# A change to a kernel

A Trainium2 kernel in raw Bass. Each change is traced through the code before it is run; then its result is given, and at the end why.

## The inputs

From the reference program:

~~~python
D_MODEL = 2048
BATCH = 1
SEQ = 512
DEPTH = 2
N_MIXERS = 4
MIX_WIDTH = D_MODEL
GROUP_WIDTH = MIX_WIDTH // N_MIXERS
HEAD_DIM = 128
N_HEADS = GROUP_WIDTH // HEAD_DIM
GLA_DK = HEAD_DIM // 2
GLA_DV = HEAD_DIM
GLA_RANK = 16
GLA_GATE_NORM = 16.0
GLA_CHUNK = 64
SWA_KV_HEADS = N_HEADS // 2
SWA_WINDOW = 128
DIFF_DQK = HEAD_DIM // 2
DIFF_BLOCK = 128
GDN_CONV = 4
GDN_CHUNK = 64
NORM_EPS = 1e-6
PROJ_SIZES = (
    N_HEADS * GLA_DK, N_HEADS * GLA_DK, N_HEADS * GLA_DV, GLA_RANK, GROUP_WIDTH,
    N_HEADS * HEAD_DIM, SWA_KV_HEADS * HEAD_DIM, SWA_KV_HEADS * HEAD_DIM, GROUP_WIDTH,
    N_HEADS * 2 * DIFF_DQK, N_HEADS * 2 * DIFF_DQK, N_HEADS * HEAD_DIM, GROUP_WIDTH,
    3 * GROUP_WIDTH, N_HEADS, N_HEADS, GROUP_WIDTH,
)
PROJ_WIDTH = 7192
kernel_name = "hybrid_parallel_heads_gla_swa_diff_gdn"
_drawn_inputs = setup_inputs
def setup_inputs(seed: int = 0) -> dict:
    key = jax.random.key(seed)
    ks = jax.random.split(key, 20)
    f32 = jnp.float32
    nrm = lambda k, shape: jax.random.normal(k, shape, f32)
    dt = jnp.exp(jax.random.uniform(ks[17], (DEPTH, N_HEADS), f32) * (math.log(0.1) - math.log(0.001)) + math.log(0.001))
    return {
        'x': nrm(ks[0], (BATCH, SEQ, D_MODEL)),
        'norm_g': 1.0 + 0.02 * nrm(ks[1], (DEPTH, D_MODEL)),
        'w_in': nrm(ks[2], (DEPTH, D_MODEL, PROJ_WIDTH)) * D_MODEL ** -0.5,
        'w_out': nrm(ks[3], (DEPTH, MIX_WIDTH, D_MODEL)) * MIX_WIDTH ** -0.5,
        'gla_w_lr2': nrm(ks[4], (DEPTH, GLA_RANK, N_HEADS * GLA_DK)) * GLA_RANK ** -0.5,
        'gla_b_lr2': 0.1 * nrm(ks[5], (DEPTH, N_HEADS * GLA_DK)),
        'gla_norm_g': 1.0 + 0.02 * nrm(ks[6], (DEPTH, GLA_DV)),
        'swa_q_norm_g': 1.0 + 0.02 * nrm(ks[7], (DEPTH, HEAD_DIM)),
        'swa_k_norm_g': 1.0 + 0.02 * nrm(ks[8], (DEPTH, HEAD_DIM)),
        'swa_sinks': nrm(ks[9], (DEPTH, N_HEADS)),
        'diff_q_norm_g': 1.0 + 0.02 * nrm(ks[10], (DEPTH, DIFF_DQK)),
        'diff_k_norm_g': 1.0 + 0.02 * nrm(ks[11], (DEPTH, DIFF_DQK)),
        'diff_lambda': 0.1 * nrm(ks[12], (DEPTH, 4, DIFF_DQK)),
        'diff_subln_g': 1.0 + 0.02 * nrm(ks[13], (DEPTH, HEAD_DIM)),
        'gdn_conv_w': nrm(ks[14], (DEPTH, GDN_CONV, 3 * GROUP_WIDTH)) * GDN_CONV ** -0.5,
        'gdn_A_log': jnp.log(jax.random.uniform(ks[15], (DEPTH, N_HEADS), f32, 1.0, 16.0)),
        'gdn_dt_bias': dt + jnp.log(-jnp.expm1(-dt)),
        'gdn_norm_g': 1.0 + 0.02 * nrm(ks[16], (DEPTH, HEAD_DIM)),
    }
def setup_inputs(seed=0):
    import zlib
    import numpy as np
    out = dict(_drawn_inputs(seed))
    spreads = {}
    factors = {'gla_b_lr2': 3.2,
     'gla_norm_g': 6.782,
     'swa_q_norm_g': 8.0,
     'swa_k_norm_g': 8.0,
     'diff_q_norm_g': 8.0,
     'diff_k_norm_g': 8.0,
     'diff_lambda': 4.35,
     'diff_subln_g': 8.0,
     'gdn_norm_g': 7.168,
     'swa_sinks': 64.0}
    for name, (base, spread) in spreads.items():
        noise = np.random.default_rng([zlib.crc32(name.encode()), seed]).standard_normal(out[name].shape)
        drawn = base * np.exp(spread * noise) if base else spread * noise
        out[name] = __import__('jax').numpy.asarray(drawn.astype(out[name].dtype))
    for name, factor in factors.items():
        out[name] = (out[name] * factor).astype(out[name].dtype)
    return out
~~~

## The kernel

This version passes the check below. Parts that the changes do not touch are left out, as marked.

~~~python
import math
from contextlib import ExitStack
import concourse.bass as bass
import numpy as np
from concourse import mybir
F32 = mybir.dt.float32
F32R = mybir.dt.float32r
U8 = mybir.dt.uint8
ALU = mybir.AluOpType
ACT = mybir.ActivationFunctionType
AX = mybir.AxisListType
P = 128
DEPTH, SEQ, D_MODEL = 2, 512, 2048
TILES = SEQ // P
KT = D_MODEL // P
GW = 512
HEADS, HD, DK = 4, 128, 64
# ... lines 18 to 25 left out
CHUNKS = ["dq", "dk", "dv", "dz", "bz", "az", "aq", "av", "bq", "bkv", "cq", "ck", "cv", "cz"]
GATES = ("dz", "az", "bz", "cz")
OUT_GROUPS = [3, 0, 1, 2]
IN_KTS = len(CHUNKS) * KT
OUT_KTS = TILES * 3 * HEADS
LAST_KTS = TILES * HEADS
LAYER_KTS = IN_KTS + OUT_KTS + LAST_KTS
# ... lines 33 to 50 left out
    def __init__(self, sem, steps, before=0):
        self.sem, self.steps, self.before = sem, steps, before
# ... lines 53 to 68 left out
T = range(TILES)
# ... lines 70 to 115 left out
def swa_pe():
    out = []
    for t in T:
# ... lines 119 to 127 left out
def dif_pe():
    out = []
    for t in reversed(T):
# ... lines 131 to 135 left out
def dif_act():
    out = []
    for t in reversed(T):
# ... lines 139 to 146 left out
def dif_dve():
    out = []
    for t in reversed(T):
# ... lines 150 to 161 left out
def hybrid_trunk(nc, x, wstream, wsmall, pcol, prow, wlr, cf, masks, out):
    ctx = ExitStack()
    with ctx:
# ... lines 165 to 206 left out
        upto, after, upto_all, after_all = (cf_sb[:, 128 * i:128 * i + 128] for i in range(1, 5))
# ... lines 208 to 296 left out
        X_DVE = Steps(sem("x_dve"), [s for n in T for s in [f"lo{4*n+i}" for i in range(4)] + [f"pair{n}"] +
# ... lines 298 to 311 left out
        A_PE = Steps(sem("gla_pe"), names("", T, GLA_PE))
        A_ACT = Steps(sem("gla_act"), names("", T, GLA_ACT))
        A_DVE = Steps(sem("gla_dve"), ["zero_s", "zero_a", "upto", "after"] + names("", T, GLA_DVE))
        B_PE = Steps(sem("swa_pe"), swa_pe())
        B_ACT = Steps(sem("swa_act"), names("", T, SWA_ACT))
        B_DVE = Steps(sem("swa_dve"), names("", T, SWA_DVE))
        R_PE = Steps(sem("prep_pe"), names("", T, PREP_PE))
        R_ACT = Steps(sem("prep_act"), names("", T, PREP_ACT))
        N_ACT = Steps(sem("norm_act"), names("", T, NORM_ACT))
        N_DVE = Steps(sem("norm_dve"), names("", T, NORM_DVE))
        back = list(reversed(T))
# ... lines 323 to 400 left out
        def _(pe):
# ... lines 402 to 407 left out
            def project(l, q, kt0, kts, act_kt, turned=False, ahead=None, mixer=None, stages=1, skip=0,
                        spread=1.0, last_of=True):
                slots_n, given = int(spread * 2 * (kts - skip)), 0
                for k in range(kts):
                    if ahead:
                        ahead(k)
                    n = l * LAYER_KTS + kt0 + k
                    hi, lo = w_hi[:, n // 2 % HI, n % 2], w_lo[:, n % RING]
                    pe.wait_ge(w_ready, l * LAYER_KTS + (kt0 + k + 1))
                    for b in range(4):
                        if k == 0:
                            pe.wait_ge(acc_free, acc_free_value(l, q, b))
                        c = slice(b * P, b * P + P)
                        a = act_kt + k
                        if turned:
                            terms = [(hi[:, c], actT_hi[:, a]), (hi[:, c], actT_lo[:, a]), (lo[:, c], actT_hi[:, a])]
                        else:
                            terms = [(actT_hi[:, a, c], hi), (actT_hi[:, a, c], lo), (actT_lo[:, a, c], hi)]
                        for i, (lhsT, rhs) in enumerate(terms):
                            last = nc.tensor.matmul(acc[b][:, :], lhsT, rhs, start=(k == 0 and i == 0),
                                                    stop=(k == kts - 1 and i == 2))
                        if b == 3:
                            last.then_inc(kt_done, 1)
                        elif k == kts - 1:
                            last.then_inc(acc_ready, 1)
                        if mixer and b % 2 and k >= skip:
                            n = 2 * (k - skip) + b // 2 + 1
                            while given * slots_n < n * stages and given < stages:
                                next(mixer, None)
                                given += 1
                assert not mixer or given == stages
                if mixer and last_of:
                    for _ in mixer:
                        pass
# ... lines 442 to 669 left out
                pe.wait_ge(R_ACT.sem, R_ACT.at(l, f"{t}.kT"))
                for i in range(2):
                    pe.wait_ge(B_ACT.sem, B_ACT.at(l, f"{t}.p{2*i+1}"))
                    for h in (2 * i, 2 * i + 1):
                        for m in range(n):
                            last = nc.tensor.transpose(mix[i][:, 256 * (h % 2) + P * m:256 * (h % 2) + P * m + P],
                                                       W["SB"][:, h, P * m:P * m + P], ident)
                    last.then_inc(B_PE.sem, B_PE.one(f"{t}.pt{i}"))
                yield
                yield
                if t == TILES - 1:
                    values(t)
            def dif(l, t):
                n = t + 1
                qT, kT, v = (slot(SLOT[c]) for c in ("cq", "ck", "cv"))
                def scores(h):
                    if h:
                        pe.wait_ge(C_DVE.sem, C_DVE.at(l, f"{t}.b{h-1}1"))
                    elif t < TILES - 1:
                        pe.wait_ge(C_DVE.sem, C_DVE.at(l, f"{t+1}.b{HEADS-1}1"))
                    else:
                        pe.wait_ge(S_DVE.sem, S_DVE.at(l, f"ylo{3*HEADS-1}"))
                    for m in range(2):
                        r = slice(DK * m, DK * m + DK)
                        last = nc.tensor.matmul(mix[m][:, 0:P * n], qT[r, t, HD * h:HD * h + HD],
                                                kT[r, 0:n, HD * h:HD * h + HD], start=True, stop=True)
                    last.then_inc(C_PE.sem, C_PE.one(f"{t}.s{h}"))
                def turn(h):
                    pe.wait_ge(C_DVE.sem, C_DVE.at(l, f"{t}.w{h}"))
                    if h:
                        pe.wait_ge(C_ACT.sem, C_ACT.at(l, f"{t}.wT{h-1}"))
                    for j in range(n):
                        last = nc.tensor.transpose(mh[2][:, j], Z["S"][h % 2][0][:, P * j:P * j + P], ident)
                    last.then_inc(C_PE.sem, C_PE.one(f"{t}.t{h}"))
                def values(h):
                    pe.wait_ge(C_ACT.sem, C_ACT.at(l, f"{t}.wT{h}"))
                    if h == 0 and t < TILES - 1:
                        pe.wait_ge(C_DVE.sem, C_DVE.at(l, f"{t+1}.os"))
                    for j in range(n):
                        last = nc.tensor.matmul(mh[3][:, h], Z["WT"][h % 2][:, j], v[:, j, HD * h:HD * h + HD],
                                                start=(j == 0), stop=(j == n - 1))
                    last.then_inc(C_PE.sem, C_PE.one(f"{t}.v{h}"))
                def pair_scores(g):
                    if g:
                        pe.wait_ge(C_DVE.sem, C_DVE.at(l, f"{t}.b11"))
                    else:
                        pe.wait_ge(C_DVE.sem, C_DVE.at(l, f"{t+1}.b{HEADS-1}1"))
                    for h in (2 * g, 2 * g + 1):
                        for m in range(2):
                            r = slice(DK * m, DK * m + DK)
                            last = nc.tensor.matmul(mix[m][:, 256 * (h % 2):256 * (h % 2) + P * n],
                                                    qT[r, t, HD * h:HD * h + HD], kT[r, 0:n, HD * h:HD * h + HD],
                                                    start=True, stop=True)
                    last.then_inc(C_PE.sem, C_PE.one(f"{t}.s{g}"))
                def pair_turn(g):
                    pe.wait_ge(C_DVE.sem, C_DVE.at(l, f"{t}.w{2*g+1}"))
                    if g:
                        pe.wait_ge(C_ACT.sem, C_ACT.at(l, f"{t}.wT0"))
                    for i in range(2):
                        for j in range(n):
                            last = nc.tensor.transpose(mh[2][:, n * i + j],
                                                       Z["S"][g][0][:, 256 * i + P * j:256 * i + P * j + P], ident)
                    last.then_inc(C_PE.sem, C_PE.one(f"{t}.t{g}"))
                def pair_values(g):
                    pe.wait_ge(C_ACT.sem, C_ACT.at(l, f"{t}.wT{g}"))
                    if g == 0:
                        pe.wait_ge(C_DVE.sem, C_DVE.at(l, f"{t+1}.os"))
                    for i in range(2):
                        h = 2 * g + i
                        for j in range(n):
                            last = nc.tensor.matmul(mh[3][:, h], Z["WT"][g][:, n * i + j], v[:, j, HD * h:HD * h + HD],
                                                    start=(j == 0), stop=(j == n - 1))
                    last.then_inc(C_PE.sem, C_PE.one(f"{t}.v{g}"))
                if t < TWO_HEADS:
                    pair_scores(0)
                    yield
                    pair_scores(1)
                    yield
                    yield
                    for g in range(2):
# ... lines 750 to 756 stand in the diff
                scores(1)
# ... lines 758 to 769 stand in the diff
                    pe.wait_ge(consts_in, 16)
                pe.wait_ge(X_DVE.sem, X_DVE.at(l, "g3"))
                for t in T:
                    nc.tensor.matmul(mix[2][:, t:t + 1], sumsq[:, t * P:t * P + P], ones[:, 0:1],
                                     start=True, stop=True)
                nc.tensor.matmul(mix[1][:, :], ones, sumsq, start=True, stop=True) \
                    .then_inc(S_PE.sem, S_PE.one("rsum"))
            def turn_y(l, k):
                src = slot(SLOT[("dz", "az", "bz", "cz")[k // 4]])
                if k == 0:
                    pe.wait_ge(B_DVE.sem, B_DVE.at(l, f"{TILES-1}.y3"))
                    pe.wait_ge(R_ACT.sem, R_ACT.at(l, f"{TILES-1}.kT"))
                elif k == 3 * HEADS:
                    pe.wait_ge(C_DVE.sem, C_DVE.at(l, "0.y3"))
                elif k >= 4:
                    pe.wait_ge(S_DVE.sem, S_DVE.at(l, f"ylo{k-4}"))
                for t in T:
                    last = nc.tensor.transpose(mh[k % 4][:, t], src[:, t, (k % 4) * P:(k % 4) * P + P], ident)
                last.then_inc(S_PE.sem, S_PE.one(f"yT{k}"))
            for l in range(DEPTH):
                def h_ready(k, l=l):
                    pe.wait_ge(X_DVE.sem, X_DVE.at(l, f"lo{k}"))
                    if k == KT - 1:
                        x_sums(l)
                project(l, 0, 0, KT, 0, turned=True, ahead=h_ready)
                pe.wait_ge(ws_ready, l + 2)
                if l == 0:
                    pe.wait_ge(ones_done, 1)
                for k in range(0, KT, 4):
                    for i in range(4):
                        rows = slice(SM * i, SM * i + SM)
                        last = nc.tensor.matmul(mix[0][rows, :], ws[:, (k + i) * SM:(k + i) * SM + SM], xT[:, k + i],
                                                start=(k == 0), stop=(k + 4 == KT))
                last.then_inc(S_PE.sem, S_PE.one("small"))
                def gates_ready(k, l=l):
                    if k == 4:
                        pe.wait_ge(S_DVE.sem, S_DVE.at(l, "smT"))
                        pe.wait_ge(S_ACT.sem, S_ACT.at(l, "rrow"))
                        for t in T:
                            last = nc.tensor.matmul(mix[1][:, 2 * HEADS * t:2 * HEADS * t + 2 * HEADS],
                                                    smT[0:SMALL_ROWS, t * P:t * P + P], pick, start=True, stop=True)
                        last.then_inc(S_PE.sem, S_PE.one("ba"))
                project(l, 1, KT, KT, 0, turned=True, ahead=gates_ready)
                project(l, 2, 2 * KT, KT, 0, turned=True)
                def decay_ready(k, l=l):
                    if k == 2:
                        pe.wait_ge(S_DVE.sem, S_DVE.at(l, "gA"))
                        gl = glog[:, :, :].rearrange("p t h -> p (t h)")
                        for i, w in enumerate((upto_all, after_all, ones)):
                            last = nc.tensor.matmul(mix[3][:, 16 * i:16 * i + 16], w, gl, start=True, stop=True)
                        last.then_inc(S_PE.sem, S_PE.one("dec"))
                delta = gdn(l)
                project(l, 3, 3 * KT, KT, 0, ahead=decay_ready, mixer=delta, stages=GDN_STAGES["dz"], skip=8,
                        last_of=False)
                for t in T:
                    project(l, 4 + t, (4 + t) * KT, KT, 0, mixer=delta, stages=GDN_STAGES[CHUNKS[4 + t]],
                            last_of=t == TILES - 1)
                for t in T:
                    project(l, 8 + t, (8 + t) * KT, KT, 0, mixer=gla(l, t), stages=6, skip=1, spread=0.75)
                for i in range(2):
                    def both(l=l, i=i):
                        for t in (2 * i, 2 * i + 1):
                            yield from swa(l, t)
                    def y_first(k, l=l):
                        if k == KT - 1:
                            for m in range(4):
# ... lines 836 to 841 stand in the diff
                            for m in (2 * k - 8, 2 * k - 7):
                                turn_y(l, m)
                        if n == 0:
                            pe.wait_ge(S_DVE.sem, S_DVE.at(l, f"ylo{k}"))
# ... lines 846 to 853 stand in the diff
                            pe.wait_ge(S_DVE.sem, S_DVE.at(l, f"ylo{12+k}"))
                    project(l, 18 + n, IN_KTS + OUT_KTS + 4 * n, 4, 12, turned=True, ahead=c_ready)
        @block.scalar
        def _(act):
            act.sem_inc(acc_free, 4)
            act.sem_inc(xout, 1)
            def take_out(l, c, banks=range(4)):
                q = CHUNKS.index(c)
                for b in banks:
                    wait_acc(act, l, q, b, q * KT + KT - 1)
                    r = (xr_half if c in GATES else xr)[:, l, b:b + 1]
                    nc.scalar.activation(slot(SLOT[c])[:, b], acc[b][:, :], ACT.Copy, scale=r) \
                        .then_inc(acc_free, 1)
            def rms(l, St, t, ln, r, src, dst, scale, ready):
                ready()
                nc.scalar.activation(dst, src, ACT.Ln, bias=eps_t[:, :], scale=scale).then_inc(St.sem, St.one(ln))
                act.wait_ge(St.sem, St.at(l, ln))
                nc.scalar.activation(dst, dst, ACT.Exp, scale=-0.5).then_inc(St.sem, St.one(r))
            def x_high(l, k):
                if l:
                    n, b = k // 4, k % 4
                    act.wait_ge(acc_free, acc_free_after(l - 1, 18 + n, b))
                    if k >= 12:
                        act.wait_ge(kt_done, kt_value(l - 1, LAYER_KTS - 1))
                elif k in [p.start for p in X_PIECES]:
                    act.wait_ge(xin[[p.start for p in X_PIECES].index(k)], 16)
                nc.scalar.activation(actT_hi[:, k], xT[:, k], ACT.Copy, scale=pcv(l, PC["norm"] + k)) \
                    .then_inc(X_ACT.sem, X_ACT.one(f"hi{k}"))
            def x_square(l, k):
                if k >= 8 and k % 4 == 0:
                    act.wait_ge(X_DVE.sem, X_DVE.at(l, f"g{k//4-2}"))
                nc.scalar.activation(sq[:, k % 8], xT[:, k], ACT.Square).then_inc(X_ACT.sem, X_ACT.one(f"sq{k}"))
            def x_split(l, k):
                x_high(l, k)
                x_square(l, k)
            def x_scale(l):
                s = lambda step: (S_ACT.sem, S_ACT.one(step))
                act.wait_ge(S_PE.sem, S_PE.at(l, "rsum"))
                nc.scalar.activation(rrow, mix[1][:, :], ACT.Ln, bias=eps_t[:, :], scale=1.0 / D_MODEL) \
                    .then_inc(*s("lnr"))
                nc.scalar.activation(xr[:, l], mix[2][:, 0:TILES], ACT.Ln, bias=eps_t[:, :], scale=1.0 / D_MODEL) \
                    .then_inc(*s("lnx"))
                act.wait_ge(S_ACT.sem, S_ACT.at(l, "lnr"))
                nc.scalar.activation(rrow, rrow, ACT.Exp, scale=-0.5).then_inc(*s("rrow"))
                act.wait_ge(S_ACT.sem, S_ACT.at(l, "lnx"))
                nc.scalar.activation(xr[:, l], xr[:, l], ACT.Exp, scale=-0.5).then_inc(*s("xr"))
                act.wait_ge(S_ACT.sem, S_ACT.at(l, "xr"))
                nc.scalar.activation(xr_half[:, l], xr[:, l], ACT.Copy, scale=0.5).then_inc(*s("half"))
                act.wait_ge(S_ACT.sem, S_ACT.at(l, "half"))
            act.dma_start(pcol_all[:, :, :], pcol.rearrange("l p n -> p l n")).then_inc(norm_in, 16)
            act.wait_ge(zeros_done, 1)
            nc.scalar.activation(stat[:, 95:96], zeros[:, :], ACT.Copy)
            act.wait_ge(norm_in, 16)
            def w_hi_first(g):
                act.wait_ge(raw_in[g % RAW], g // RAW * 16 + 16)
                if g >= HI:
                    act.wait_ge(kt_done, RING + 2 * (g - HI) + 2)
                for k in range(2):
                    nc.scalar.activation(w_hi[:, g % HI, k], w_raw[:, g % RAW, k], ACT.Copy).then_inc(hi_made, 1)
            for k in range(KT):
                if k == 0:
                    x_high(0, 0)
                if k % 2 == 0:
                    w_hi_first(k // 2)
                if k:
                    x_high(0, k)
                x_square(0, k)
                if k == 3:
                    for l in range(DEPTH):
                        act.dma_start(prow_all[:, l], prow[l, 0:12].partition_broadcast(P)).then_inc(params_in, 16)
                        act.dma_start(slot(3)[:, 2 + l, 0:NPR], prow[l].partition_broadcast(P)).then_inc(params_in, 16)
                if k == 7:
                    act.dma_start(cf_sb[:, :], cf).then_inc(consts_in, 16)
                if k == KT - 1:
                    act.dma_start(slot(3).rearrange("p a b -> p (a b)")[:, 0:masks_n], masks).then_inc(masks_in, 16)
            for l in range(DEPTH):
                if l == 0:
                    act.wait_ge(lam_steps, 2 * DEPTH)
                    nc.scalar.activation(stat[:, 32:32 + 2 * DEPTH], stat[:, 0:2 * DEPTH], ACT.Exp) \
                        .then_inc(lam_act, 1)
# ... lines 934 to 1034 left out
                for t in T:
# ... lines 1036 to 1087 left out
                for t in T:
# ... lines 1089 to 1107 left out
                    for i, c in enumerate(("q", "k")):
                        w(R_PE, c)
                        g = PC[f"g{c}_c"]
                        nc.scalar.activation(slot(SLOT["c" + c])[:, t], mix[i][:, :], ACT.Copy,
                                             scale=pcv(l, g)).then_inc(R_ACT.sem, R_ACT.one(f"{t}.{c}T"))
# ... lines 1113 to 1122 left out
                def y_hi(k):
                    if k < 12:
                        act.wait_ge(kt_done, kt_value(l, IN_KTS - KT + k))
# ... lines 1126 to 1185 left out
                for n in T:
# ... lines 1187 to 1198 left out
        def _(dve):
# ... lines 1200 to 1234 left out
            def x_group(l, n):
# ... lines 1236 to 1244 left out
                dve.tensor_tensor(sq[:, a:a + 2], sq[:, a:a + 2], sq[:, a + 2:a + 4], ALU.add).then_inc(*s("pair"))
                dve.wait_ge(X_DVE.sem, X_DVE.at(l, f"pair{n}"))
                if n:
                    dve.tensor_tensor(sq[:, a], sq[:, a], sq[:, a + 1], ALU.add).then_inc(*s("four"))
                    dve.wait_ge(X_DVE.sem, X_DVE.at(l, f"four{n}"))
                    dve.tensor_tensor(sumsq, sumsq, sq[:, a], ALU.add).then_inc(*s("g"))
                else:
                    dve.tensor_tensor(sumsq, sq[:, a], sq[:, a + 1], ALU.add).then_inc(*s("g"))
            def gate(St, l, t, Zs, tmp):
# ... lines 1254 to 1256 left out
                dve.scalar_tensor_tensor(Zs, tmp, 1.0, Zs, ALU.add, ALU.mult).then_inc(St.sem, St.one(f"{t}.g3"))
# ... lines 1258 to 1261 left out
            for l in range(DEPTH):
# ... lines 1263 to 1278 left out
                def taps(c, b):
# ... lines 1280 to 1285 left out
                    for i, prev in ((2, "t3"), (1, "t2"), (0, "t1")):
                        dve.wait_ge(CONV_DVE.sem, CONV_DVE.at(l, f"{c}{b}{prev}"))
                        d = 3 - i
                        dve.scalar_tensor_tensor(dst[:, d:], src[:, 0:SEQ - d], tap[i], dst[:, d:],
                                                 ALU.mult, ALU.add).then_inc(CONV_DVE.sem, CONV_DVE.one(f"{c}{b}t{i}"))
# ... lines 1291 to 1293 left out
                def silu(c, b):
                    dst = slot(CONV[c])[:, b]
                    dve.wait_ge(CONV_ACT.sem, CONV_ACT.at(l, f"{c}{b}"))
                    dve.scalar_tensor_tensor(dst, general[:, b % 2], 1.0, dst, ALU.add, ALU.mult) \
                        .then_inc(CONV_DVE.sem, CONV_DVE.one(f"{c}{b}mul"))
                def conv(c):
                    for b in T:
# ... lines 1301 to 1306 left out
                dve.tensor_scalar(beta[:, :, :], beta[:, :, :], 1.0, None, ALU.add).then_inc(*si("b1"))
# ... lines 1308 to 1312 left out
                dve.tensor_tensor(av, av, prow_all[:, l, PR["dtb"]:PR["dtb"] + 4].unsqueeze(1)
                                  .broadcast_to([P, TILES, HEADS]), ALU.add).then_inc(*si("av"))
# ... lines 1315 to 1318 left out
                dve.scalar_tensor_tensor(glog[:, :, :], av, 0.0, t16, ALU.max, ALU.add).then_inc(*si("sp"))
# ... lines 1320 to 1339 left out
                def gdn_mean(t):
# ... lines 1341 to 1344 left out
                    dve.scalar_tensor_tensor(G["mo"], G["redo"], 1.0 / HD, G["cq"], ALU.mult, ALU.add) \
# ... lines 1346 to 1353 left out
                def sums_of(t):
# ... lines 1355 to 1360 left out
                    dve.tensor_scalar(G["cq"], G["ss"][:, 0:4], EPS, EPS * HD, ALU.add, ALU.mult) \
# ... lines 1362 to 1394 left out
                def new_state(t):
                    gw(D_PE, f"{t}.s")
                    if t:
                        for h in H:
                            dve.scalar_tensor_tensor(U["S"][:, h], U["S"][:, h], decs[:, 2, t, h:h + 1], mh[1][:, h],
                                                     ALU.mult, ALU.add).then_inc(*gi(f"{t}.{('s0', 's1', 's2', 's')[h]}"))
                    else:
                        dve.tensor_copy(U["S"], mh[1]).then_inc(*gi(f"{t}.s"))
                def outputs(t):
                    gw(D_PE, f"{t}.o")
                    if t:
                        gw(D_DVE, f"{t}.qs")
                        dve.tensor_tensor(U["QS"][t % 2], mh[0], U["QS"][t % 2], ALU.add).then_inc(*gi(f"{t}.o"))
                    else:
                        dve.tensor_copy(U["QS"][0], mh[0]).then_inc(*gi(f"{t}.o"))
                for u in TWOS:
# ... lines 1411 to 1416 left out
                    dve.tensor_tensor(X2_cols, ident[:, 0:CH].unsqueeze(1).broadcast_to([P, 8, CH]),
                                      ident[:, CH:P].unsqueeze(1).broadcast_to([P, 8, CH]), ALU.add) \
# ... lines 1419 to 1425 left out
                    for lv in range(1, LEVELS + 1):
# ... lines 1427 to 1439 left out
                        elif u == 0 and lv < 2 + TILES:
# ... lines 1441 to 1466 left out
                for t in T:
# ... lines 1468 to 1492 left out
                    for j in range(2):
                        if j:
                            w(A_DVE, "s01")
                        for p in range(2):
                            dve.scalar_tensor_tensor(V["S"][:, (2 * t + j + 1) % 3, p], V["S"][:, (2 * t + j) % 3, p],
                                                     V["DECT"][:, 2 * p + j:2 * p + j + 1], mh[j][:, p],
                                                     ALU.mult, ALU.add).then_inc(*s(f"s{j}{p}"))
# ... lines 1500 to 1527 left out
                for t in T:
# ... lines 1529 to 1531 left out
                    for h in H:
                        w(B_PE, f"s{h//2}")
                        dve.scalar_tensor_tensor(W["SB"][:, h, 0:n], win[:, 256 - n:256], -SLOPES_B[h],
                                                 mix[2 + h // 2][:, 256 * (h % 2):256 * (h % 2) + n],
                                                 ALU.mult, ALU.add).then_inc(*s(f"b{h}"))
# ... lines 1537 to 1543 left out
                    dve.tensor_tensor(sd, sb2, prow_all[:, l, PR["sink"]:PR["sink"] + 4], ALU.add).then_inc(*s("es"))
# ... lines 1545 to 1549 left out
                    dve.tensor_tensor(se, sc, sd, ALU.add).then_inc(*s("den"))
# ... lines 1551 to 1566 left out
                        .then_inc(*si(f"ylo{k}"))
                def add(q, n, last_kt):
                    for b in range(4):
                        wait_acc(dve, l, q, b, last_kt)
                        xs = xT[:, 4 * n + b]
                        dve.tensor_tensor(xs, acc[b][:, :], xs, ALU.add).then_inc(acc_free, 1)
                for k in range(12):
                    y_lo(k)
                def dif_sum(t):
                    dve.wait_ge(C_ACT.sem, C_ACT.at(l, f"{t}.sqo"))
                    dve.reduce_sum(ss[:, 0:4], Z["SQO"], AX.X).then_inc(C_DVE.sem, C_DVE.one(f"{t}.redo"))
                def dif_out(t):
                    gz = slot(SLOT["cz"])[:, t].rearrange("p (h c) -> p h c", h=HEADS)
                    dve.wait_ge(C_ACT.sem, C_ACT.at(l, f"{t}.ro"))
                    dve.wait_ge(C_DVE.sem, C_DVE.at(l, f"{t}.os"))
                    for h in H:
                        dve.scalar_tensor_tensor(gz[:, h], Z["OS"][:, h], stat[:, 44 + h:45 + h], gz[:, h],
                                                 ALU.mult, ALU.mult).then_inc(C_DVE.sem, C_DVE.one(f"{t}.y{h}"))
                for t in back:
                    w = lambda st, s, t=t: dve.wait_ge(st.sem, st.at(l, f"{t}.{s}"))
                    s = lambda step, t=t: (C_DVE.sem, C_DVE.one(f"{t}.{step}"))
                    n = P * (t + 1)
                    def pair_max(g):
                        w(C_PE, f"s{g}")
                        for i in range(2):
                            h = 2 * g + i
                            for m in range(2):
                                dve.scalar_tensor_tensor(Z["S"][g][m][:, 256 * i:256 * i + n],
                                                         dist[:, 384 - P * t:384 - P * t + n], -SLOPES_C[h],
                                                         mix[m][:, 256 * i:256 * i + n], ALU.mult, ALU.add) \
                                    .then_inc(*s(f"b{h}{m}"))
                        w(C_DVE, f"b{2*g+1}1")
                        both = slot(3)[:, 2 * g:2 * g + 2].rearrange("p m (i c) -> p m i c", i=2)[:, :, :, 0:n]
                        dve.tensor_reduce(stat[:, 32 + 4 * g:36 + 4 * g].rearrange("p (i m) -> p m i", m=2), both, AX.X,
                                          ALU.max, negate=True).then_inc(*s(f"m{g}"))
                    def pair_weights(g):
                        w(C_ACT, f"p{2*g+1}1")
                        r = stat[:, 16 + 4 * g:20 + 4 * g]
                        dve.reciprocal(r, cden[:, 4 * g:4 * g + 4]).then_inc(*s(f"r{g}"))
                        w(C_DVE, f"r{g}")
                        dve.scalar_tensor_tensor(stat[:, 24 + 2 * g:26 + 2 * g], r[:, 1::2], neg_lam[:, l:l + 1],
                                                 cden[:, 4 * g:4 * g + 4:2], ALU.mult, ALU.mult).then_inc(*s(f"c{g}"))
                        w(C_DVE, f"c{g}")
                        for i in range(2):
                            h, c = 2 * g + i, slice(256 * i, 256 * i + n)
                            dve.scalar_tensor_tensor(Z["S"][g][0][:, c], Z["S"][g][1][:, c], stat[:, 24 + h:25 + h],
                                                     Z["S"][g][0][:, c], ALU.mult, ALU.add).then_inc(*s(f"w{h}"))
                    if t < TWO_HEADS:
                        pair_max(0)
                        dif_sum(t + 1)
                        pair_max(1)
                        pair_weights(0)
                        dif_out(t + 1)
                        pair_weights(1)
                    for h in H if t >= TWO_HEADS else ():
                        S = Z["S"][h % 2]
                        w(C_PE, f"s{h}")
                        if h >= 2:
                            w(C_PE, f"t{h-2}")
                        for m in range(2):
                            dve.scalar_tensor_tensor(S[m][:, 0:n], dist[:, 384 - P * t:384 - P * t + n], -SLOPES_C[h],
                                                     mix[m][:, 0:n], ALU.mult, ALU.add).then_inc(*s(f"b{h}{m}"))
                        for m in range(2):
                            w(C_DVE, f"b{h}{m}")
                            dve.tensor_reduce(stat[:, 32 + 2 * h + m:33 + 2 * h + m], S[m][:, 0:n], AX.X, ALU.max,
                                              negate=True).then_inc(*s(f"m{h}{m}"))
                        if t < TILES - 1 and h < 2:
                            (dif_sum, dif_out)[h](t + 1)
                        w(C_ACT, f"p{h}1")
                        dve.reciprocal(stat[:, 16 + 2 * h:18 + 2 * h], cden[:, 2 * h:2 * h + 2]) \
                            .then_inc(*s(f"r{h}"))
                        w(C_DVE, f"r{h}")
                        dve.scalar_tensor_tensor(stat[:, 24 + h:25 + h], stat[:, 17 + 2 * h:18 + 2 * h],
                                                 cden[:, 2 * h:2 * h + 1], neg_lam[:, l:l + 1], ALU.mult, ALU.mult) \
                            .then_inc(*s(f"c{h}"))
                        w(C_DVE, f"c{h}")
                        dve.scalar_tensor_tensor(S[0][:, 0:n], S[1][:, 0:n], stat[:, 24 + h:25 + h], S[0][:, 0:n],
                                                 ALU.mult, ALU.add).then_inc(*s(f"w{h}"))
                    gz = slot(SLOT["cz"])[:, t].rearrange("p (h c) -> p h c", h=HEADS)
                    gate(C_DVE, l, t, gz, Z["GATE"])
# ... lines 1647 to 1652 stand in the diff
                        dif_sum(0)
# ... lines 1654 to 1660 stand in the diff
                    if l + 1 < DEPTH and n:
                        x_group(l + 1, n - 1)
def constants():
    s, c = np.arange(P)[:, None], np.arange(P)[None, :]
    same = (s // CH) == (c // CH)
    f = [s == c, same & (s <= c), same & (s > c), s <= c, s > c]
    f = [a.astype(np.float32) for a in f]
    d = s + P - np.arange(2 * P)[None, :]
    f.append(np.where((d >= 0) & (d < P), d, BIG).astype(np.float32))
    d = s + 3 * P - np.arange(7 * P)[None, :]
    f.append(np.where(d >= 0, d, BIG).astype(np.float32))
    f.append(np.ones((P, P), np.float32))
    f.append((s // CH == c[:, 0:2]).astype(np.float32))
    f.append((s % SM == RANK + c[:, 0:2 * HEADS]).astype(np.float32))
    u = []
    r, e = s % CH, c % CH
    for lv in range(LEVELS):
        b = 2 ** lv
        u.append(((r // (2 * b)) == (e // (2 * b))) & ((r // b) % 2 == 1) & ((e // b) % 2 == 0))
    return np.concatenate(f, 1), np.concatenate(u, 1).astype(np.float32)
def kernel(**inputs):
    import concourse.bacc as bacc
    from concourse.bass_utils import run_bass_kernel_spmd
    a = {k: np.asarray(v) for k, v in inputs.items()}
    L = DEPTH
    win = a["w_in"].reshape(L, KT, P, -1)
    parts = [win[..., OFF[c]:OFF[c] + GW] for c in CHUNKS]
    wo = a["w_out"].reshape(L, 4, HEADS, P, D_MODEL)[:, OUT_GROUPS].reshape(L, KT, P, D_MODEL)
    parts += [wo[:, 0:12, :, n * GW:n * GW + GW] for n in range(TILES)]
    parts += [wo[:, 12:16, :, n * GW:n * GW + GW] for n in range(TILES)]
    ws = np.concatenate(parts, 1).reshape(L, PAIRS, 2, P, GW).transpose(0, 1, 3, 2, 4)
    wstream = np.ascontiguousarray(ws).reshape(L * PAIRS, P, 2 * GW)
    sm = np.concatenate([win[..., OFF["alr"]:OFF["alr"] + RANK], win[..., OFF["dbeta"]:OFF["dbeta"] + 2 * HEADS]], -1)
    wsmall = np.zeros((L, P, KT, SM), np.float32)
    wsmall[..., 0:NSM] = sm.transpose(0, 2, 1, 3)
    wsmall = wsmall.reshape(L, P, KT * SM)
    pcol = np.zeros((L, P, NPC), np.float32)
    pcol[:, :, 0:KT] = a["norm_g"].reshape(L, KT, P).transpose(0, 2, 1)
    pcol[:, :, 16:20] = a["gdn_norm_g"][:, :, None]
    pcol[:, :, 20:24] = a["gla_norm_g"][:, :, None]
    pcol[:, :, 24:28] = 1.0
    pcol[:, :, 28:32] = a["diff_subln_g"][:, :, None]
    pcol[:, :, PC["gq_b"]] = a["swa_q_norm_g"]
    pcol[:, :, PC["gk_b"]] = a["swa_k_norm_g"]
    for i in range(2):
        pcol[:, DK * i:DK * i + DK, PC["gq_c"]] = a["diff_q_norm_g"]
        pcol[:, DK * i:DK * i + DK, PC["gk_c"]] = a["diff_k_norm_g"]
    pcol[:, :, PC["conv"]:] = a["gdn_conv_w"].reshape(L, 4, 12, P).transpose(0, 3, 2, 1).reshape(L, P, 48)
    prow = np.zeros((L, NPR), np.float32)
    prow[:, 0:4] = a["swa_sinks"]
    prow[:, 4:8] = a["gdn_A_log"]
    prow[:, 8:12] = a["gdn_dt_bias"]
    prow[:, 12:12 + 4 * DK] = a["diff_lambda"].reshape(L, 4 * DK)
    init = [0.8 - 0.6 * math.exp(-0.3 * l) for l in range(L)]
    prow[:, PR["linit"]] = init
    prow[:, PR["one_less"]] = [1.0 - i for i in init]
    wlr = np.zeros((L, P, HEADS * DK), np.float32)
    for i in range(0, P, SM):
        wlr[:, i:i + RANK] = a["gla_w_lr2"]
    wlr[:, SMALL_ROWS] = a["gla_b_lr2"]
    cf, masks = constants()
    arrays = dict(x=a["x"].reshape(SEQ, D_MODEL).T, wstream=wstream, wsmall=wsmall, pcol=pcol, prow=prow,
                  wlr=wlr, cf=cf, masks=masks)
    arrays = {f"in_{k}": np.ascontiguousarray(v) for k, v in arrays.items()}
    nc = bacc.Bacc("TRN2", target_bir_lowering=False, num_devices=1)
    args = [nc.dram_tensor(k, v.shape, mybir.dt.from_np(v.dtype), kind="ExternalInput").ap()
            for k, v in arrays.items()]
    args.append(nc.dram_tensor("out_x", (D_MODEL, SEQ), F32, kind="ExternalOutput").ap())
    hybrid_trunk(nc, *args)
    r = run_bass_kernel_spmd(nc, [arrays], core_ids=[0])
    return np.ascontiguousarray(r.results[0]["out_x"].T).reshape(1, SEQ, D_MODEL)
~~~

## The check

Each version is built for the chip and then run in the instruction-level simulator with its race detector on. The run must end, and the outputs must be finite and agree with the reference within bounds. A version can fail by a data race, a semaphore race, a deadlock, NaN or inf, wrong values, a read of memory that it has not written, or a refusal by the build. The simulator fills memory that was never written with NaN and refuses most reads of bytes that still belong to an earlier tile.

## Change 1, to the kernel above

~~~diff
--- before.py
+++ after.py
@@ -750,7 +750,8 @@
                         pair_turn(g)
                         yield
                         pair_values(g)
-                        yield
+                        if g == 0 or t == 0:
+                            yield
                     return
                 scores(0)
                 yield
@@ -758,12 +759,15 @@
                 yield
                 yield
                 for h in H:
-                    turn(h)
-                    yield
+                    if h < HEADS - 1:
+                        turn(h)
+                        yield
                     values(h)
-                    yield
                     if h + 2 < HEADS:
                         scores(h + 2)
+                        yield
+                    elif h == HEADS - 2:
+                        turn(h + 1)
                         yield
             def x_sums(l):
                 if l == 0:
@@ -836,6 +840,10 @@
                                 turn_y(l, m)
                     project(l, 12 + i, (12 + i) * KT, KT, 0, mixer=both(), stages=(13, 13)[i], skip=(2, 0)[i],
                             spread=(0.95, 0.85)[i], ahead=y_first if i else None)
+                def differential(l=l):
+                    for t in reversed(T):
+                        yield from dif(l, t)
+                differential = differential()
                 for n in T:
                     def y_ready(k, n=n, l=l):
                         if n == TILES - 1 and k >= 10:
@@ -846,8 +854,9 @@
                             for m in (4 + 2 * k, 5 + 2 * k):
                                 if m < 3 * HEADS:
                                     turn_y(l, m)
-                    project(l, 14 + n, IN_KTS + 12 * n, 12, 0, turned=True, ahead=y_ready, mixer=dif(l, TILES - 1 - n),
-                            stages=(13, 13, 7, 7)[n], skip=(4 if n == 0 else 0), spread=(1.0, 0.8, 0.7, 0.6)[n])
+                    project(l, 14 + n, IN_KTS + 12 * n, 12, 0, turned=True, ahead=y_ready, mixer=differential,
+                            stages=(9, 9, 6, 7)[n], skip=(4 if n == 0 else 0), spread=(1.0, 1.0, 0.85, 0.6)[n],
+                            last_of=n == TILES - 1)
                 for n in T:
                     def c_ready(k, n=n, l=l):
                         if n == 0:
@@ -1647,6 +1656,8 @@
                     if t == TILES - 1:
                         dve.wait_ge(xres_in, l * 16 + 16)
                         add(14, 0, IN_KTS + 11)
+                    elif t:
+                        add(14 + TILES - 1 - t, TILES - 1 - t, IN_KTS + 12 * (TILES - t) - 1)
                     w(C_PE, "v1" if t < TWO_HEADS else "v3")
                     dve.tensor_tensor(Z["OS"], mh[3], cols(stat[:, 16:24:2]), ALU.mult).then_inc(*s("os"))
                     if t == 0:
@@ -1654,7 +1665,7 @@
                         dif_out(0)
                         for k in range(12, 16):
                             y_lo(k)
-                    if t < TILES - 1:
+                    if t == 0:
                         add(14 + TILES - 1 - t, TILES - 1 - t, IN_KTS + 12 * (TILES - t) - 1)
                 for n in T:
                     add(18 + n, n, IN_KTS + OUT_KTS + 4 * n + 3)
~~~

### Trace

1. Hunks in order.
 - `dif`, pair branch: the yield after `pair_values(g)` now happens only when `g == 0 or t == 0`. It touches where PE work falls among the `acc` matmuls; the banks are `mix[0..3]`.
 - `dif`, four-head loop: `turn(3)` moves to the tail of the h=2 trip, and the yields after `values(h)` go.
 - A new generator `differential` chains `dif(l, 3)` down to `dif(l, 0)`.
 - `project` for q=14..17 gets that one generator, with stages (9, 9, 6, 7), new spreads, and `last_of` only for n=3.
 - DVE: `add(15)` and `add(16)` move ahead of the wait for `v3`/`v1` and of `os`; `add(17)` stays last. They touch `acc`, `xT` and `acc_free`.

2. Is the order of PE increments on `C_PE` kept?
 - Before, for t=3: s0, s1, t0, v0, s2, t1, v1, s3, t2, v2, t3, v3.
 - Now: s0, s1; h=0 gives t0, v0, s2; h=1 gives t1, v1, s3; h=2 gives t2, v2, then `turn(h + 1)` = t3; h=3 skips `turn` and gives v3. This is the same list.
 - The pair branch is still s0, s1, t0, v0, t1, v1. The chain runs t=3, 2, 1, 0, as the four separate generators did.
 - The body of `dif_pe` is left out, but since no step moves within the sequence, every `C_PE.at` value keeps its meaning.

3. Do the yields match the stages? `project` asserts `given == stages`.
 - Four heads: three yields up front (after `scores(0)`, then two after `scores(1)`). Then two each for h=0, h=1 and h=2, and none for h=3. That is 9.
 - The old count was 3 + 8 + 2 = 13, which agrees with the old 13.
 - Pair, t=1: 3 + 2 + 1 = 6. Pair, t=0: 3 + 4 = 7. The old pair count was 7, so t=1 and t=0 are the pair tiles.
 - The total is 31 yields against 9+9+6+7 = 31 calls.
 - Slots: n=0 has int(1.0·2·8) = 16, n=1 has 24, n=2 has int(20.4) = 20, n=3 has int(14.4) = 14. All are reached by the last `n` of 16 or 24, so `given` reaches its stages and the assert holds.

4. What falls across the project boundaries?
 - Call 9 issues t2, v2, t3 of tile 3 and stops (t2 came with call 8; call 9 resumes at `values(2)`, `turn(3)`).
 - Call 10, in project 15 at k=0 b=1, issues v3 of tile 3 and then s0 of tile 2.
 - In the same way v3 of tile 2 leads project 16, and v1 of tile 1 leads project 17.
 - So each tile's last values matmul now comes after the PE has waited `acc_free` for banks 0 and 1 of the next project.

5. Does that wait close a cycle? Project 15, k=0, runs `pe.wait_ge(acc_free, acc_free_value(l, q, b))`.
 - The freeing is `add(14, 0, IN_KTS + 11)`, which at t=3 already stands before `w(C_PE, ... "v3")`.
 - DVE reaches it after w3 of tile 3, which `turn(3)` itself waited for, and after `gate`.
 - For project 16 the freeing is `add(15, 1, IN_KTS + 23)`. With the old placement DVE would sit on v3 of tile 2 while PE sat on `acc_free`. The new `elif t: add(...)` puts it before that wait.
 - For project 17, t=1 gives `add(16, 2, IN_KTS + 35)` before `v1`. The cycle is absent at all three boundaries.

6. Can DVE, held in `add(15)`, starve project 15?
 - The ninth call there comes at the first n with 8·24 < 9n, that is n=22, k=10. It issues v2 and t3, whose waits are wT2 (from ACT) and w3.
 - DVE reaches w3 before `add(15)`. After that, project 15 is only weight-fed matmuls, since the printed `y_ready` has branches for n=0 and n=3.
 - No weight work shows in the printed DVE loop. The engine that produces `w_ready` later on is left out.

7. Does ACT block? Its differential part is left out.
 - `dif_sum` waits `sqo`, whose source `OS` is written at `os`, so `sqo` of a tile follows `os`.
 - In the earlier version DVE ran `gate` before `os` on its queue, so ACT's half of the gate had to come before `sqo`. The added `add` needs nothing from ACT, through PE, that the `v3`/`v1` wait behind it does not need too, so this order still suffices.
 - wT3 needs only t3, which is issued before the boundary.

8. PSUM order at the new adjacency.
 - `scores(0)` of tile 2 writes `mix[0]` and `mix[1]` behind `C_DVE.at(l, f"{t+1}.b{HEADS-1}1")`, so DVE's last read of them is done.
 - v3 writes `mh[3]`, and nothing reads that until `os`. v0 of the next tile waits `{t+1}.os`.
 - t0 of the next tile writes `mh[2]`. ACT's last read there is wT3, and `values(3)` on the same PE queue waited for `wT3`. The Trainium skill says that matmuls start and complete in program order.
 - For pair tile 1, `pair_turn(0)` follows `values(3)` of tile 2 by the same route, and tile 0 follows `pair_values(1)`, which waits wT1.
 - `turn(3)` straight after `values(2)` waits wT2 and w3, so bank `mh[2]` is clear.

9. SBUF buffers.
 - DVE's b00 of tile 2 overwrites `Z["S"][0]`, last transposed by t2 of tile 3. It waits s0 of tile 2 on the single `C_PE` count, which lies past t2 and t3.
 - `Z["OS"]` for tile 2 is written after `dif_out(3)` on the same DVE queue, as before. ACT's `sqo` of tile 3 is waited for by `dif_sum(3)`.

10. Do the moved adds alter values? `add(15)` touches `xT[:, 4..7]`, `add(16)` touches `xT[:, 8..11]`; `os` and the gate do not touch `xT`. The sequence 14, 15, 16, 17 is unchanged, so `acc_free` counts keep their order. For t=3 the first branch runs, for t=2 and 1 the `elif`, and for t=0 the later `if t == 0`. Each add runs exactly once.

11. Project 17 and `turn_y(12)` at k=10, which waits `C_DVE 0.y3`. Is tile 0's v1 issued by then?
 - The seventh call needs 6·14 < 7n, so n=13, k=6, b=1. It issues `pair_values(1)`.
 - DVE then runs `os`, `dif_sum(0)`, `dif_out(0)`, and only then `y_lo(12)` and `add(17)`. The wait is met.
 - In project 14 the calls start at k=4, after `turn_y` 4..11 at k=0..3; `scores(0)` of tile 3 waits `ylo11`.

12. Names: `differential = differential()` rebinds a local after binding `l` as a default. `dif` and `T` are bound in enclosing scopes, and the generator is rebuilt for each layer. `last_of=False` for n=0..2 keeps the drain from running later tiles early. At n=3 the drain finds only the end.

13. Weighing. No ordering fault, count mismatch or altered arithmetic was found. The riskiest move is v3 going behind the next project's `acc_free` wait, and `elif t:` with its `add` closes it, alongside the existing `add(14)`. The residue of doubt is the left-out ACT and weight-feed code. The forecast is that the version passes.

Verdict before the run: it passes the check (chance of passing: 91 in 100).

### Result

The version passed the check. It also gave the right result on a Trainium2 chip.

## Why change 1 passed

A near version deadlocked:

~~~text
DeadlockException: Deadlock detected!
simulate(): machine quiescent with 65 timeline(s) still parked — deadlock:
  core 0 I-14001: parked on SemWait { wait: SyncWait { sync_type: semaphore, id: 155, ant_name: Some("dif_dve"), wait_mode: sem_ge_imm, wait_value: Some(65), wait_reg: None }, receive_overhead_ns: 8 }
  core 0 I-15676: parked on SemWait { wait: SyncWait { sync_type: semaphore, id: 153, ant_name: Some("dif_pe"), wait_mode: sem_ge_imm, wait_value: Some(24), wait_reg: None }, receive_overhead_ns: 7 }
[cut]
~~~

From that version to this one:

~~~diff
--- before.py
+++ after.py
@@ -1657,4 +1657,6 @@
                         dve.wait_ge(xres_in, l * 16 + 16)
                         add(14, 0, IN_KTS + 11)
+                    elif t:
+                        add(14 + TILES - 1 - t, TILES - 1 - t, IN_KTS + 12 * (TILES - t) - 1)
                     w(C_PE, "v1" if t < TWO_HEADS else "v3")
                     dve.tensor_tensor(Z["OS"], mh[3], cols(stat[:, 16:24:2]), ALU.mult).then_inc(*s("os"))
@@ -1664,5 +1666,5 @@
                         for k in range(12, 16):
                             y_lo(k)
-                    if t < TILES - 1:
+                    if t == 0:
                         add(14 + TILES - 1 - t, TILES - 1 - t, IN_KTS + 12 * (TILES - t) - 1)
                 for n in T:
~~~

The easiest place to break was the boundary between projects. With one chained generator, v3 of tile 2 is issued only by the first `next` of project 16, at k=0, b=1. By then PE has passed `pe.wait_ge(acc_free, acc_free_value(l, q, b))` for banks 0 and 1. Those banks are freed by `add(15, ...)` on DVE. If DVE sits at `w(C_PE, "v1" if t < TWO_HEADS else "v3")` ahead of that add, PE and DVE wait on each other.

`elif t:` with its `add` puts the freeing before the wait for tiles 2 and 1. Tile 3 already had `add(14, 0, IN_KTS + 11)` there.

The near version left those adds after `os`. Its message shows a wait for `dif_pe` at 24. Each four-head tile makes 12 PE increments, so 24 is v3 of tile 2 in layer 0, the first boundary without the moved add. The waiter is likely DVE. The `dif_dve` wait at 65 likely belongs to an engine waiting for what DVE does next; the printed gate code is too partial to name the step. No PE wait on `acc_free` is printed; it likely falls in the cut part.

In the kernel before the change, each tile's generator was drained inside its own project, so v3 came before the next `acc_free` wait. The deciding rule comes from the code: an in-order stream must not wait for an increment that the other stream makes only after its own wait is met, if what meets that wait stands behind the first stream's wait.

The trace in hindsight. Step 5 decided it, resting on step 4: it named the cycle that the near version ran into, and the added line that removes it. Step 4 has a false phrase, "Call 9 issues t2, v2, t3": call 8 issues t2, and call 9 issues v2 and t3, as its own parenthesis says. Its last sentence says "each tile's", but it holds only for tiles 3, 2 and 1: tile 0's v1 is issued by the seventh call of project 17, its own project, as step 11 counts. The recounted stages (9, 9, 6, 7), the sum of 31 and the slots 16, 24, 20 and 14 hold. Steps 6 and 7 rested partly on the left-out weight feed and ACT code. The passing simulator run settles those doubts for the check, and the separate chip run gave the right result there.

To carry over. When a generator's work is carried past a project boundary, find which accumulator waits now stand before it, and check that the engine that frees those banks does so before it waits for the carried work.
